# A change to a kernel

A Trainium2 kernel in raw Bass. Each change is traced through the code before it is run; then its result is given, and at the end why.

## The inputs

From the reference program:

~~~python
D_MODEL = 1024
BATCH = 1
SEQ = 512
DEPTH = 1
D_MIX = D_MODEL
D_A = D_MIX // 2
D_B = D_MIX - D_A
CHUNK = 128
H_A = 4
HD_A = D_A // H_A
H_B = 4
HD_B = D_B // H_B
CONV_W = 31
D_FF = 4 * D_MODEL
IN_COLS = 2 * D_A + 2 * D_B
EPS = 1e-6
HEAD_DIM = 64
DSA_HEADS = 8
DIFF_HEADS = 4
DIFF_DIM = 64
IDX_HEADS = 8
IDX_DIM = 64
TOPK_MAX = 256
D_FF_2 = 4 * D_MODEL
ROPE_THETA = 10000.0
Q_BLOCK = 128
NEG = -1e30
DSA_W = DSA_HEADS * HEAD_DIM
DIFF_W = DIFF_HEADS * 2 * DIFF_DIM
MIX_W = DSA_W + DIFF_W
IN_SIZES = (DSA_W, DSA_W, DSA_W,
            IDX_HEADS * IDX_DIM, IDX_DIM, IDX_HEADS,
            DIFF_W, DIFF_W, DIFF_W)
IN_COLS_2 = int(sum(IN_SIZES))
SPLIT_POINTS = tuple(int(v) for v in np.cumsum(IN_SIZES)[:-1])
f32 = jnp.float32
_drawn_inputs = setup_inputs
def setup_inputs(seed=0):
    out = dict(first_inputs(seed))
    for name, value in second_inputs(seed + 1).items():
        if name != "x":
            out[name + "_2"] = value
    return out
def setup_inputs(seed=0):
    import zlib
    import numpy as np
    out = dict(_drawn_inputs(seed))
    spreads = {}
    factors = {'sgu_ln_g': 9.54,
     'sgu_ln_b': 23.607,
     'conv_ln_b': 3.391,
     'g_post_mix_2': 3.989,
     'g_pre_mlp_2': 12.617,
     'g_post_mlp_2': 45.136,
     'g_diff_sub_2': 12.129,
     'lambda_q1_2': 43.528,
     'lambda_k1_2': 200.0,
     'lambda_q2_2': 2.781,
     'sgu_b': 3.059}
    for name, (base, spread) in spreads.items():
        noise = np.random.default_rng([zlib.crc32(name.encode()), seed]).standard_normal(out[name].shape)
        drawn = base * np.exp(spread * noise) if base else spread * noise
        out[name] = __import__('jax').numpy.asarray(drawn.astype(out[name].dtype))
    for name, factor in factors.items():
        out[name] = (out[name] * factor).astype(out[name].dtype)
    return out
~~~

## The kernel

This version passes the check below. Parts that the changes do not touch are left out, as marked.

~~~python
from contextlib import ExitStack
import math
import numpy as np
import concourse.bass as bass
from concourse import mybir
F32 = mybir.dt.float32
F32R = mybir.dt.float32r
ALU = mybir.AluOpType
ACT = mybir.ActivationFunctionType
P = 128
D = 1024
S = 512
KT = D // P
TB = S // P
FF = 4 * D
FT = FF // P
FH = FT // 2
TAPS = 31
PAD = TAPS - 1
POOL_TAPS = 16
TAP_ROOM = 4
STARTED = (1, 3)
HEADS = 8
HD = 64
TOPK = 128
DIFF_HEADS = 4
EPS = 1e-6
NEG = -1e30
TAKEN = -3e38
LAM_INIT = 0.8 - 0.6 * math.exp(0.0)
# ... lines 31 to 37 stand in the diff
PLAIN = 8
C_GLU = 0
C_V = C_GLU + 8
C_U = C_V + 4
C_OUT1 = C_U + 4
C_FF1 = C_OUT1 + 8
C_IDXK = C_FF1 + 4 * FH
C_QI = C_IDXK + 1
C_QD = C_QI + 4
C_KD = C_QD + 4
C_VD = C_KD + 4
C_VA = C_VD + 4
C_QK = C_VA + 4
C_OUT2 = C_QK + 8
C_FF2 = C_OUT2 + 8
CHUNKS = C_FF2 + 4 * FH
E_V, E_U, E_OUT1 = 8, 12, 16
E_FF1 = E_OUT1 + 16
E_P2 = E_FF1 + 2 * FH
E_VD = E_P2 + 13
E_VA = E_VD + 4
E_QK = E_VA + 4
E_OUT2 = E_QK + 8
E_FF2 = E_OUT2 + 16
TURNED_NORMS = (0, 5, 13)
DIFF_TILES = DIFF_HEADS * TB
PAIRS = HEADS // 2
TILES = DIFF_TILES + PAIRS * TB
SPREAD_AT = {14: 0, 15: 1, 19: 2, 20: 3}
HIGH_AT = {16: 0, 17: 1, 19: 2, 20: 3}
PIECES = {19: 1, 20: 1, 21: 1, 27: 2, 30: 2, 31: 2, 32: 2}
OUT2_BANKS = (0, 6, 2, 3)
X1_BANKS = (4, 5, 6, 3)
QK_BANKS = (0, 1, 2, 0, 1, 2, 0, 2)
QK_EVICTED = (0, 0, 0, 1, 2, 3, 4, 6)
MOVES_AFTER = {C_QK + 10: 6, C_QK + 12: 7, C_QK + 13: 8, C_QK + 15: 9}
def part_at(n):
    if n < 10:
        return (n + 2) // 2, n % 2 * 4, n % 2 * 4 + 4
    if n < 13:
        return 6, (n - 10) * 3, min((n - 9) * 3, 8)
    return 7, (n - 13) * 2, (n - 12) * 2
def pieces_at(n):
    if n < min(PIECES):
        return range(0)
    first = sum(PIECES.get(m, 3) for m in range(min(PIECES), n))
    return range(first, first + PIECES.get(n, 3))
def tile_of(n):
    if n < DIFF_TILES:
        return True, n // TB, n % TB
    return False, (n - DIFF_TILES) // TB, n % TB
LATER = slice(P, S)
def rope_tokens(g):
    return LATER if g < 2 else slice(0, S)
def score_columns(n):
    tb = n % TB
    return slice(P, 3 * P) if tb == 1 else slice(0, (tb + 1) * P)
def turns_to(n):
    return n + 1 if n < DIFF_TILES else DIFF_TILES + 2 * (n - DIFF_TILES + 1)
def turns_of(n):
    return range(1 if n < DIFF_TILES else 2)
COLS = {}
_at = 0
for _name, _n in (("norm1", 8), ("norm2", 8), ("final", 8), ("pre_mix", 8), ("post_mix", 8),
                  ("pre_mlp", 8), ("conv_b", 4), ("conv_g", 4), ("conv_lb", 4),
                  ("diff_g", 1), ("sgu_g", 4), ("sgu_lb", 4), ("conv_w", 4 * TAPS)):
    COLS[_name] = _at
    _at += _n
NCOLS = _at
ROW_BS, ROW_LAM = 0, S
NROWS = S + 4 * HD
PAIR_RUNS = ((C_FF1 + PLAIN, PLAIN, FH // 2 - PLAIN // 2), (C_FF1 + 2 * FH, FH, FH // 2),
             (C_FF2 + PLAIN, 2 * FH + PLAIN, FH // 2 - PLAIN // 2),
             (C_FF2 + 2 * FH, 3 * FH, FH // 2))
ROW_ORDER = ((0, 1, 2, 3), (1, 2, 3, 0))
def pairs_of(run):
    first = sum(count for _, _, count in PAIR_RUNS[:run])
    return range(first, first + PAIR_RUNS[run][2])
def run_of(p):
    return next(run for run in range(len(PAIR_RUNS)) if p in pairs_of(run))
# ... lines 118 to 125 left out
def evacuations(f):
    return E_FF1 + f if f < 2 * FH else E_FF2 + f - 2 * FH
def square_bank(p):
    return 3 if p in (pairs_of(2)[-1], pairs_of(3)[-1]) else 5
def build(nc, a):
    ctx = ExitStack()
    with ctx:
# ... lines 133 to 150 left out
        wh = [sb(f"wh{i}", [P, 1024], F32R) for i in range(SLOTS)]
# ... lines 152 to 154 left out
        uh = sb("uh", [P, FH, S], F32R)
        ul_at = place[0]
        ul = sb("ul", [P, FH, S], F32R)
        ident = sb("ident", [P, P])
        ones = sb("ones", [P, P])
        center = sb("center", [P, P])
        mask = sb("mask", [P, S])
# ... lines 162 to 194 left out
        half = FH // 2 * S * 4
# ... lines 196 to 242 left out
        bank = [ctx.enter_context(nc.psum_tensor(f"bank{i}", [P, S], F32)) for i in range(8)]
# ... lines 244 to 260 left out
        high_ready, split_ready, chunk_done = sem("high_ready"), sem("split_ready"), sem("chunk_done")
# ... lines 262 to 325 left out
        def _(sp):
# ... lines 327 to 335 left out
            def load_rounds(first, last):
                with sp.Fori(first, last) as i:
                    for c in range(SLOTS):
                        sp.wait_ge(split_ready, i * SLOTS + (c - SLOTS + 1))
                        sp.dma_start(raw[c][:], stream[bass.ds(i * SLOTS + c, 1), :, :].rearrange("a p n -> (a p) n")
                                     ).then_inc(raw_loaded[c], 16)
            def load(n):
                sp.wait_ge(split_ready, n - SLOTS + 1)
# ... lines 344 to 368 left out
            load_range(C_FF1 + FH + SLOTS, C_FF1 + 2 * FH + SLOTS)
            load_behind_pairs(1)
            load_range(C_FF1 + 3 * FH + SLOTS, moving * SLOTS)
# ... lines 372 to 376 left out
            load_range((moving + 3) * SLOTS, C_FF2 + PLAIN + SLOTS)
            load_behind_pairs(2)
            load_range(C_FF2 + FH + SLOTS, C_FF2 + 2 * FH + SLOTS)
            load_behind_pairs(3)
            load_range(C_FF2 + 3 * FH + SLOTS, CHUNKS)
# ... lines 382 to 394 left out
        def _(pool):
            nc.gpsimd.memset(ident[:], 0.0).then_inc(consts_ready, 1)
            nc.gpsimd.memset(mask[:], 0.0).then_inc(consts_ready, 1)
# ... lines 398 to 403 left out
            nc.gpsimd.affine_select(out=mask[:, S - P:], in_=mask[:, S - P:], compare_op=ALU.is_ge, fill=NEG,
                                    base=0, pattern=[[-1, P]], channel_multiplier=1).then_inc(consts_ready, 1)
            nc.gpsimd.memset(ones[:], 1.0).then_inc(consts_ready, 1)
# ... lines 407 to 410 left out
            def high(c):
                nc.gpsimd.tensor_scalar(wh[c][:], raw[c][:], 1.0, 1.0, ALU.mult, ALU.mult).then_inc(high_ready, 1)
            def low(c):
                nc.gpsimd.tensor_tensor(wl[c][:], raw[c][:], wh[c][:].bitcast(F32), ALU.subtract
                                        ).then_inc(split_ready, 1)
            pool.wait_ge(half_loaded, 16)
            for i in range(4):
                quarter = slice(256 * i, 256 * i + 256)
                if i < 2:
                    nc.gpsimd.tensor_scalar(wh[0][:, quarter], raw[0][:, quarter], 1.0, 1.0, ALU.mult, ALU.mult
# ... lines 421 to 425 left out
                nc.gpsimd.tensor_tensor(wl[0][:, quarter], raw[0][:, quarter], wh[0][:, quarter].bitcast(F32),
                                        ALU.subtract).then_inc(half_split if i < 3 else split_ready, 1)
            pool.wait_ge(raw_loaded[1], 16)
            nc.gpsimd.tensor_scalar(wh[1][:, 512:], raw[1][:, 512:], 1.0, 1.0, ALU.mult, ALU.mult).then_inc(high_ready, 1)
# ... lines 430 to 464 left out
            def head_low(h):
                pool.wait_ge(mixb_high, h + 1)
                nc.gpsimd.tensor_tensor(ul[:, 4 + h], tmb[2 + h % 2][:], uh[:, 4 + h].bitcast(F32), ALU.subtract
# ... lines 468 to 509 left out
            def split_pair(p):
                n = chunk_of(p)
                a, b = raw[n % SLOTS], raw[(n + 1) % SLOTS]
                high_a, low_a = wh[slot_of(p, 0)], wl[slot_of(p, 0)]
                high_b, low_b = wh[slot_of(p, 3)], wl[slot_of(p, 3)]
# ... lines 515 to 522 left out
                nc.gpsimd.tensor_tensor(low_a[:, 512:], a[:, 512:], high_a[:, 512:].bitcast(F32), ALU.subtract
                                        ).then_inc(split_ready, 1)
# ... lines 525 to 529 left out
                nc.gpsimd.tensor_tensor(low_b[:, 0:512], b[:, 512:], high_b[:, 0:512].bitcast(F32), ALU.subtract
                                        ).then_inc(split_ready, 1)
# ... lines 532 to 549 left out
            split_rounds((C_FF1 + FH) // SLOTS + 1, (C_FF1 + 2 * FH) // SLOTS)
            split_pairs(1)
            split_rounds((C_FF1 + 3 * FH) // SLOTS + 1, last_round)
# ... lines 553 to 557 left out
            split_rounds(last_round + 1, (C_FF2 + 3) // SLOTS)
            second_round = (C_FF2 + 3) // SLOTS
            for n in range(second_round * SLOTS, second_round * SLOTS + SLOTS):
                split_chunk(n)
                if n == C_FF2 + 3:
                    x4_squares()
            for n in range(second_round * SLOTS + SLOTS, C_FF2 + PLAIN):
                split_chunk(n)
            split_pairs(2)
            for n in range(C_FF2 + FH + SLOTS, C_FF2 + 2 * FH):
                split_chunk(n)
            split_pairs(3)
            for n in range(C_FF2 + 3 * FH + SLOTS, CHUNKS):
# ... lines 571 to 576 left out
        def _(pe):
# ... lines 578 to 582 left out
            def chunk_transposed(s, out, mh, ml, operand=None, tiles0=0, start=True, stop=True, hooks={},
                                 tokens=slice(0, S)):
                for k in range(8):
# ... lines 586 to 588 left out
                    last = three(out, wh[s][:, ks], wl[s][:, ks], mh[:, tiles0 + k, tokens], ml[:, tiles0 + k, tokens],
# ... lines 590 to 593 left out
            def group_natural(n0, b0, before, between=()):
                for j in range(4):
                    s = (n0 + j) % SLOTS
                    pe.wait_ge(split_ready, n0 + j + 1)
                    for t in range(TB):
# ... lines 599 to 602 left out
                        for kk in range(2):
                            k = 2 * j + kk
                            ws = slice(kk * 512, kk * 512 + 512)
                            mm(out, xh[:, k, ts], wh[s][:, ws], start=k == 0, stop=False)
                            mm(out, xh[:, k, ts], wl[s][:, ws], start=False, stop=False)
                            last = mm(out, xl[:, k, ts], wh[s][:, ws], start=False, stop=k == 7)
# ... lines 609 to 613 left out
            def high_halves(n0, banks, tiles0, evacuated_before):
                for tokens in (EARLY, LATE):
# ... lines 616 to 619 left out
                    for c, b in enumerate(banks):
                        s = (n0 + c) % SLOTS
                        if tokens is EARLY:
                            pe.wait_ge(split_ready, n0 + c + 1)
                            pe.wait_ge(evacuated, evacuated_before + c + 1)
                        mm(bank[b][:, tokens], wh[s][:, 0:P], xh[:, 0, tokens], start=tokens is EARLY, stop=False)
                        mm(bank[b][:, tokens], wl[s][:, 0:P], xh[:, 0, tokens], start=False, stop=False)
            def several(n0, banks, tiles0, between=None, evacuated_before=None, lag=0, begun=0):
                for turn in range(8 + lag * (len(banks) - 1)):
                    for c, b in enumerate(banks):
                        k = turn - lag * c
# ... lines 631 to 637 left out
                        if k == (4 if n0 + c == 0 else 0):
                            pe.wait_ge(split_ready, n0 + c + 1)
                        if k == 0 and evacuated_before is not None:
                            pe.wait_ge(evacuated, evacuated_before + c + 1)
                        mm(bank[b][:], wh[s][:, ks], xh[:, k], start=k == 0, stop=False)
                        mm(bank[b][:], wl[s][:, ks], xh[:, k], start=False, stop=False)
                    for c, b in enumerate(banks):
                        k = turn - lag * c
                        if not 0 <= k < 8:
                            continue
                        s = (n0 + c) % SLOTS
                        if k < begun:
                            pe.wait_ge(x4_half_low, 1)
                        pe.wait_ge(xl_ready, tiles0 + k + 1)
                        last = mm(bank[b][:], wh[s][:, k * P:k * P + P], xl[:, k], start=False, stop=k == 7)
                        if k == 7:
                            last.then_inc(chunk_done, 1)
                    if between is not None:
                        between(turn)
            def norm_sums(i, src, which, ready, count, src2=None):
                if i >= 1:
                    pe.wait_ge(bc_used, i)
                pe.wait_ge(ready, count)
                for t in range(TB):
                    if i in TURNED_NORMS:
                        last = nc.tensor.transpose(NB[:, t * P:t * P + P], src[:, t * P:t * P + P], ident[:])
                    else:
                        last = mm(NB[:, t:t + 1], src[:, t * P:t * P + P], inv[:, which:which + 1],
                                  start=True, stop=True)
                if src2 is not None:
                    for t in range(TB):
                        last = mm(NB[:, 4 + t:5 + t], src2[:, t * P:t * P + P], inv[:, which:which + 1],
                                  start=True, stop=True)
                last.then_inc(sums_done, 1)
            def head_sums(h):
                at = 4 * (h % 2)
                if h == 0:
                    pe.wait_ge(bc_used, 8)
                elif h == 2:
                    pe.wait_ge(bc_used, 10)
                pe.wait_ge(head_sq, 5 + h)
                pe.wait_ge(eps_scaled, h + 1)
                mm(NB[:, at:at + TB], ident[:], scaled_eps[:, TB * h:TB * h + TB], start=True, stop=False)
                for t in range(TB):
                    last = mm(NB[:, at + t:at + t + 1], sq[h % 2][:, t * P:t * P + P], inv[:, 1:2],
                              start=False, stop=t == TB - 1)
                last.then_inc(sums_done, 1)
            def norm_sums_last(i, count):
                pe.wait_ge(bc_used, i)
                mean = inv[:, 0:1].to_broadcast([P, P])
                pe.wait_ge(sq_added, count - 1)
                for t in range(TB):
                    mm(NB[:, t * P:t * P + P], ss[:, t * P:t * P + P], mean, start=t == 0, stop=False)
                pe.wait_ge(half_square, 1)
                for t in range(TB):
                    if t == 2:
                        pe.wait_ge(sq_ready, count)
                    last = mm(NB[:, t * P:t * P + P], sq[1][:, t * P:t * P + P], mean, start=False, stop=t == TB - 1)
                last.then_inc(sums_done, 1)
            def spread(out, r):
                for t in range(TB):
                    last = nc.tensor.transpose(out[:, t * P:t * P + P], r[:, t:t + 1].to_broadcast([P, P]), ident[:])
                return last
            def norm_spread(i):
                pe.wait_ge(rn_ready, i + 1)
                r = rn1[:] if i == 6 else rn[:, 4:8] if i in (9, 11) else rn[:, 0:4]
                spread(NB, r).then_inc(bc_done, 1)
            def conv_center(h):
                if h:
                    pe.wait_ge(cm_ready, h)
                pe.wait_ge(conv_merged, h + 1 + h // 3)
                mm(bank[4][:], center[:], conv_p[:] if h == 3 else conv_o[:, h % 2], start=True, stop=True
                   ).then_inc(centered, 1)
            def mix_tokens(h):
                if h == 0:
                    pe.wait_ge(v_normed, TB)
                pe.wait_ge(evacuated, E_U + h + 1)
                for c in range(TB):
                    last = mm(bank[h][:, c * P:c * P + P], vg[:, c, h * P:h * P + P], sguw[:, h],
                              start=True, stop=True)
                last.then_inc(mixed, 1)
            def mix_weight_sums():
                pe.wait_ge(sguw_masked, 1)
                pe.wait_ge(bc_used, 1)
                mm(NB[:], ones[:], sguw[:].rearrange("p a b -> p (a b)"), start=True, stop=True).then_inc(mix_sums, 1)
            def first_head_sums():
# ... lines 724 to 731 stand in the diff
                    if k == 6:
                        pe.wait_ge(split_ready, 1)
                    elif k % 2 == 0:
                        pe.wait_ge(half_split, k // 2 + 1)
                    pe.wait_ge(xh_ready, k + 1)
                    mm(bank[0][:], wh[0][:, ks], xh[:, k], start=k == 0, stop=False)
                    mm(bank[0][:], wl[0][:, ks], xh[:, k], start=False, stop=False)
                    pe.wait_ge(xl_ready, k + 1)
                    last = mm(bank[0][:], wh[0][:, ks], xl[:, k], start=False, stop=k == KT - 1)
                last.then_inc(chunk_done, 1)
            def chunk_highs_first(c, between=None):
                if c == 1:
                    pe.wait_ge(scalar_high, 1)
                else:
                    pe.wait_ge(high_ready, c + 1)
                for k in range(KT):
                    ks = slice(k * P, k * P + P)
                    if c == 1 and k == 4:
                        pe.wait_ge(high_ready, 2)
                    mm(bank[c][:], wh[c][:, ks], xh[:, k], start=k == 0, stop=False)
                    mm(bank[c][:], wh[c][:, ks], xl[:, k], start=False, stop=False)
                if between is not None:
                    between()
                pe.wait_ge(split_ready, c + 1)
                for k in range(KT):
                    last = mm(bank[c][:], wl[c][:, k * P:k * P + P], xh[:, k], start=False, stop=k == KT - 1)
                last.then_inc(chunk_done, 1)
            pe.wait_ge(zeros_ready, 1)
            for _ in range(2):
                mm(bank[1][:], tmp[0][:, 0:P], tmp[0][:], start=True, stop=True)
            first_chunk()
            chunk_highs_first(1)
            chunk_highs_first(2, lambda: norm_sums(0, ss, 0, sq_added, KT))
            pe.wait_ge(split_ready, 4)
            chunk_transposed(3, bank[3][:], xh, xl, hooks={1: lambda: norm_spread(0)})
            for n in range(C_GLU + 4, C_V):
                pe.wait_ge(split_ready, n + 1)
                pe.wait_ge(evacuated, n - 3)
                chunk_transposed(n % SLOTS, bank[n % 4][:], xh, xl)
                if n == C_GLU + 5:
                    mix_weight_sums()
            group_natural(C_V, 0, E_V - 4, between=(lambda: conv_center(0), first_head_sums, lambda: norm_spread(1)))
            for m in range(4):
                n = C_U + m
                pe.wait_ge(split_ready, n + 1)
                pe.wait_ge(evacuated, n - 3)
                chunk_transposed(n % SLOTS, bank[m][:], xh, xl)
                if m:
                    mix_tokens(m - 1)
            mix_tokens(3)
            conv_center(1)
            def out1_highs(o, ks):
                n = C_OUT1 + o // 2
                if o % 2 == 0:
                    pe.wait_ge(split_ready, n + 1)
                if o < 4:
                    pe.wait_ge(mixa_low, o + 1)
                else:
                    pe.wait_ge(evacuated, E_OUT1 + o - 3)
                for k in ks:
                    pe.wait_ge(mixa_high, k + 1)
                    ws = slice(k * 256 + o % 2 * P, k * 256 + o % 2 * P + P)
                    mm(bank[o % 4][:], wh[n % SLOTS][:, ws], uh[:, k], start=k == 0, stop=False)
                    mm(bank[o % 4][:], wl[n % SLOTS][:, ws], uh[:, k], start=False, stop=False)
            def out1_lows(o):
                n = C_OUT1 + o // 2
                for k in range(4):
                    pe.wait_ge(mixa_low, k + 1)
                    ws = slice(k * 256 + o % 2 * P, k * 256 + o % 2 * P + P)
                    last = mm(bank[o % 4][:], wh[n % SLOTS][:, ws], ul[:, k], start=False, stop=k == 3)
                last.then_inc(chunk_done if o % 2 else first_even_done, 1)
            def out1_heads(o, ks):
                for k in ks:
                    c, i = divmod(3 * o + k, 8)
                    n = C_OUT1 + 4 + c
                    pe.wait_ge(split_ready, n + 1)
                    if k == 0:
                        pe.wait_ge(evacuated, E_OUT1 + o + 5)
                    pe.wait_ge(mixb_low, k + 1)
                    ws = slice(i * P, i * P + P)
                    last = three(bank[o % 4][:], wh[n % SLOTS][:, ws], wl[n % SLOTS][:, ws],
                                 uh[:, 4 + k], ul[:, 4 + k], k == 0, k == 2)
# ... lines 814 to 817 left out
            def out1_last(o):
                n = C_OUT1 + 7
                if o == 0:
                    pe.wait_ge(split_ready, n + 1)
# ... lines 822 to 827 left out
                last = three(bank[X1_BANKS[o % 4]][:], wh[n % SLOTS][:, ws], wl[n % SLOTS][:, ws], uh[:, 7], ul[:, 7],
# ... lines 829 to 856 left out
            def feed_first(c0, e0, xl0, i, squares, between=None):
                together = 3
                if c0 == C_FF2:
                    high_halves(c0, range(together), xl0, e0 - 4)
                several(c0, range(together), xl0, between, evacuated_before=e0 - 4, begun=c0 == C_FF2)
                pe.wait_ge(xl_ready, xl0 + KT)
                for c in range(together, PLAIN):
                    pe.wait_ge(split_ready, c0 + c + 1)
# ... lines 865 to 867 left out
            def product(out, slot, part, mh, ml):
                for k in range(4):
                    ks = slice(512 * part + k * P, 512 * part + k * P + P)
                    last = three(out, wh[slot][:, ks], wl[slot][:, ks], mh(k), ml(k), k == 0, k == 3)
                return last
            def pair(p):
# ... lines 874 to 878 left out
                pe.wait_ge(split_ready, n + 1)
# ... lines 880 to 922 left out
                pe.wait_ge(split_ready, n + 2)
# ... lines 924 to 929 left out
            def feed_forward(h, c0):
# ... lines 931 to 934 left out
                else:
                    pe.wait_ge(evacuated, evacuations(2 * FH - 1))
                dn0 = c0 + 2 * FH * h + FH
                for c in range(4):
                    o, kk = divmod(c, 2)
                    pe.wait_ge(split_ready, dn0 + c + 1)
                    if kk == 0 and h:
                        pe.wait_ge(down_out, 8 * h + o - 1)
                    chunk_transposed((dn0 + c) % SLOTS, bank[4 + o][:], uh, ul, tiles0=8 * kk,
                                     operand=(ul_ready, h * FH + 8 * kk) if o == 0 else None,
                                     start=kk == 0, stop=kk == 1, hooks={0: spread_kept} if c == h == 0 else {})
                with pe.Fori(1, 4) as r:
                    for c in range(4):
                        o, kk = divmod(c, 2)
                        pe.wait_ge(split_ready, r * 4 + (dn0 + c + 1))
                        if kk == 0:
                            pe.wait_ge(down_out, r * 2 + (8 * h + o - 1))
                        chunk_transposed((dn0 + c) % SLOTS, bank[4 + o][:], uh, ul, tiles0=8 * kk,
                                         start=kk == 0, stop=kk == 1)
            feed_first(C_FF1, E_FF1, KT, 5, 2 * KT, lambda turn: out1_last(4 + turn) if turn < 4 else None)
            feed_forward(0, C_FF1)
            feed_forward(1, C_FF1)
            def project(n, u, operand=None, hooks={}, tokens=slice(0, S)):
                pe.wait_ge(split_ready, n + 1)
# ... lines 959 to 1022 left out
            def turn(n):
# ... lines 1024 to 1061 left out
            def out2_part(o, k, slot, out):
                pe.wait_ge(xl_ready, 3 * KT + (k + 4) % 8 + 1)
                ws = slice(k % 4 * 256 + o % 2 * P, k % 4 * 256 + o % 2 * P + P)
                return three(out[:], wh[slot][:, ws], wl[slot][:, ws], xh[:, k], xl[:, k], k % 4 == 0, k % 4 == 3)
            def out2_piece(piece):
                o, k = divmod(piece, 4)
                n = C_OUT2 + o // 2
                if k == 0:
                    if o % 2 == 0:
                        pe.wait_ge(split_ready, n + 1)
# ... lines 1072 to 1080 left out
            def project_part(c, k0, k1):
                out, slot = bank[QK_BANKS[c]], (C_QK + c) % SLOTS
                if k0 == 0:
                    pe.wait_ge(split_ready, C_QK + c + 1)
                    pe.wait_ge(evacuated, E_QK + QK_EVICTED[c])
                for k in range(k0, k1):
                    ks = slice(k * P, k * P + P)
                    last = three(out[:], wh[slot][:, ks], wl[slot][:, ks], xh[:, k], xl[:, k], k == 0, k == 7)
                if k1 == 8:
                    last.then_inc(chunk_done, 1)
            def step(n):
# ... lines 1092 to 1101 left out
                if 0 <= n < TILES:
                    turn(n)
# ... lines 1104 to 1117 left out
            def out2(m, ks):
                n = C_OUT2 + 4 + m
                pe.wait_ge(split_ready, n + 1)
# ... lines 1121 to 1140 left out
            keep_warm(WARM_MIDDLE)
            def rows_group(n0, h, d):
# ... lines 1143 to 1145 left out
                for j in range(tail):
                    n = n0 + j
                    s = n % SLOTS
                    pe.wait_ge(split_ready, n + 1)
                    if j == 0 and d == 1:
                        pe.wait_ge(evacuated, E_FF2 + (h + 1) * FH)
                    for t in order:
# ... lines 1153 to 1161 left out
                        for kk in range(2):
                            f = 2 * j + kk
                            ws = slice(kk * 512, kk * 512 + 512)
                            if d == 0 and t == 0:
                                pe.wait_ge(ul_ready, 2 * FH + h * FH + f + 1)
                            mm(out, uh[:, f, ts], wh[s][:, ws], start=f == 0, stop=False)
                            mm(out, uh[:, f, ts], wl[s][:, ws], start=False, stop=False)
                            last = mm(out, ul[:, f, ts], wh[s][:, ws], start=False, stop=f == 15)
# ... lines 1170 to 1172 left out
                for t in range(TB):
                    ts = slice(t * P, t * P + P)
                    for j in range(tail, 8):
                        s = (n0 + j) % SLOTS
                        pe.wait_ge(split_ready, n0 + j + 1)
                        for kk in range(2):
                            f = 2 * j + kk
                            ws = slice(kk * 512, kk * 512 + 512)
                            mm(bank[t][:], uh[:, f, ts], wh[s][:, ws], start=False, stop=False)
                            mm(bank[t][:], uh[:, f, ts], wl[s][:, ws], start=False, stop=False)
                            last = mm(bank[t][:], ul[:, f, ts], wh[s][:, ws], start=False, stop=f == 15)
                    if tail < 8:
                        last.then_inc(rows_done, 1)
            for h in range(2):
                if h == 0:
                    feed_first(C_FF2, E_FF2, 4 * KT, 13, 6 * KT)
                for p in pairs_of(2 + h):
                    pair(p)
                for d in range(2):
                    rows_group(C_FF2 + 2 * FH * h + FH + 8 * d, h, d)
        @block.scalar
        def _(act):
# ... lines 1195 to 1222 left out
            for k in range(KT):
                act.wait_ge(x_loaded[k], 16)
                A(xh[:, k], x[:, k], ACT.Copy, scale=col("norm1", k)).then_inc(xh_ready, 1)
                if k == 3:
                    act.wait_ge(raw_loaded[0], 16)
                    A(wh[0][:, 512:], raw[0][:, 512:], ACT.Copy).then_inc(high_ready, 1)
            act.wait_ge(raw_loaded[1], 16)
            A(wh[1][:, 0:512], raw[1][:, 0:512], ACT.Copy).then_inc(scalar_high, 1)
# ... lines 1231 to 1352 left out
            def sum_round(p, i):
# ... lines 1354 to 1359 left out
                A(wh[slot_of(p, role)][:, 512 * part:512 * part + 512], bank[7 - made % 2][:], ACT.Copy
# ... lines 1361 to 1366 left out
            def raise_tile(p, i):
# ... lines 1368 to 1371 left out
                A(uh[:, f % FH], pair_buffer(p, i), ACT.Square).then_inc(uh_ready, 1)
# ... lines 1373 to 1418 left out
            act.wait_ge(chunk_done, C_FF1 + 3 * FH)
# ... lines 1420 to 1589 left out
            plain_tiles(C_FF2, 2 * FH, 13, 4, pairs_of(2)[0], "pre_mlp")
# ... lines 1591 to 1599 left out
            act.wait_ge(chunk_done, C_FF2 + 2 * FH)
            pair_tiles(3)
            act.wait_ge(chunk_done, C_FF2 + 3 * FH)
# ... lines 1603 to 1629 left out
        def _(dve):
# ... lines 1631 to 1739 left out
            def head_low(h):
                dve.wait_ge(mixb_high, h + 1)
                dve.wait_ge(mixb_low, h)
                V.tensor_tensor(ul[:, 4 + h], bank[4][:], uh[:, 4 + h].bitcast(F32), ALU.subtract
# ... lines 1744 to 1761 left out
            def shifted_mix(h):
# ... lines 1763 to 1765 left out
                V.scalar_tensor_tensor(out=out, in0=out, scalar=col("sgu_g", h),
                                       in1=mix_shift[:, h].unsqueeze(1).to_broadcast([P, TB, P]),
# ... lines 1768 to 1772 left out
            def gated_low(h):
                dve.wait_ge(mixa_high, h + 1)
                V.tensor_tensor(ul[:, h], bank[h][:], uh[:, h].bitcast(F32), ALU.subtract).then_inc(mixa_low, 1)
# ... lines 1776 to 1940 left out
            def weight_rest(p, i):
# ... lines 1942 to 1945 left out
                V.tensor_tensor(wl[slot][:, at], bank[7 - made % 2][:], wh[slot][:, at].bitcast(F32), ALU.subtract
# ... lines 1947 to 1981 left out
            def rest_of_tile(f, src):
                dve.wait_ge(square_ready, f + 1)
                V.tensor_tensor(ul[:, f % FH], src, uh[:, f % FH].bitcast(F32), ALU.subtract).then_inc(ul_ready, 1)
# ... lines 1985 to 2046 left out
            for k in range(KT):
                scaled_down(k, C_FF1 + FH, 0)
# ... lines 2049 to 2059 left out
            for k in range(KT):
                scaled_down(k, C_FF1 + 3 * FH, 8)
                low_part(k, x[:, k], fgp[:, k:k + 1])
                if k == 0:
                    dve.wait_ge(uh_ready, 2 * FH)
# ... lines 2065 to 2126 left out
            def index_scores(i0):
                for i in range(i0, i0 + 4):
# ... lines 2129 to 2140 left out
                    if h == HEADS - 1:
                        dve.wait_ge(score_step, i + 1)
                        link(V.tensor_tensor(work[:, tb, N - P:N], work[:, tb, N - P:N], mask[:, S - P:], ALU.add))
# ... lines 2144 to 2181 left out
            for _ in range(TOPK // 8 - 3):
# ... lines 2183 to 2187 left out
            def shift(n):
                diff, h, tb = tile_of(n)
                N = (tb + 1) * P
                m = mask[:, S - N:] if diff or tb == 0 else work[:, tb, 0:N]
# ... lines 2192 to 2352 left out
            plain_run(C_FF2, 13, 4, pairs_of(2)[0], "pre_mlp")
# ... lines 2354 to 2370 left out
            for t in range(TB):
                rows_out(C_FF2 + FH, 0, t)
# ... lines 2373 to 2381 left out
            for i, t in enumerate(ROW_ORDER[1]):
                rows_out(C_FF2 + FH + 8, 3, i)
# ... lines 2384 to 2387 left out
            for t in range(TB):
                rows_out(C_FF2 + 3 * FH, 6, t)
# ... lines 2390 to 2419 left out
def kernel(**inputs):
# ... lines 2421 to 2437 left out
    def feed_forward(w_up, w_down, lay):
        up, dn = tiles(w_up, P).reshape(2, FH, P, 1024), lay(w_down)
# ... lines 2440 to 2482 left out
~~~

## The check

Each version is built for the chip and then run in the instruction-level simulator with its race detector on. The run must end, and the outputs must be finite and agree with the reference within bounds. A version can fail by a data race, a semaphore race, a deadlock, NaN or inf, wrong values, a read of memory that it has not written, or a refusal by the build. The simulator fills memory that was never written with NaN and refuses most reads of bytes that still belong to an earlier tile.

## Change 1, to the kernel above

~~~diff
--- before.py
+++ after.py
@@ -31,7 +31,7 @@
 IDX_SCALE = (8 ** -0.5) * (64 ** -0.5)
 ATT_SCALE = 64 ** -0.5
 SLOTS = 4
-WARM_MIDDLE = 2
+WARM_MIDDLE = 12
 Q = S // 2
 EARLY = slice(0, Q)
 LATE = slice(Q, S)
@@ -724,8 +724,12 @@
                 pe.wait_ge(mix_shifts, 4)
                 norm_sums(1, sq[0], 1, head_sq, 1)
             def keep_warm(turns):
-                for _ in range(turns):
-                    mm(bank[0][:], ones[:], mask[:], start=True, stop=True)
+                moved = ul[:, FH - 1]
+                for turn in range(turns):
+                    source = (moved, moved.rearrange("p (a b) -> p b a", b=2), moved.rearrange("p (a b) -> p b a", a=2),
+                              moved[:, 0:1].to_broadcast([P, S]), moved.rearrange("p (a b) -> p b a", b=16),
+                              moved.rearrange("p (a b) -> p b a", a=16))[turn // 2]
+                    mm(bank[0][:], ul[:, FH - 2, 0:P], source, start=True, stop=True)
             def first_chunk():
                 for k in range(KT):
                     ks = slice(k * P, k * P + P)
~~~

### Trace

1. The diff, hunk by hunk.
- Hunk 1: `WARM_MIDDLE` goes from 2 to 12. Its printed use is `keep_warm(WARM_MIDDLE)` on TensorE, after `out2` is defined and before `feed_first(C_FF2, ...)`.
- Hunk 2: `keep_warm` still writes `bank[0][:]` with `start=True, stop=True`. The stationary operand changes from `ones[:]` (F32) to `ul[:, FH - 2, 0:P]` (F32R). The moving operand changes from `mask[:]` to one of six views of `ul[:, FH - 1]` (F32R), chosen by `turn // 2`. No semaphore is added or removed.

2. Indices. FT = 4096 / 128 = 32 and FH = 16, so the operands are tile 14 (columns 0 to 127) and tile 15 of `ul`, shape [128, 16, 512]. Turns 0 and 1 take index 0, turns 6 and 7 index 3, turns 10 and 11 index 5. The tuple has six entries, so 12 turns fit. No other call of `keep_warm` is printed.

3. Shapes of the views, in element steps along a partition of 512.
- Index 0: step 1, count 512.
- Index 1 (`b=2`, "p b a"): [2, 256], steps 1 and 2.
- Index 2 (`a=2`): [256, 2], steps 1 and 256.
- Index 3: column 0 broadcast, step 0, count 512.
- Index 4 (`b=16`): [16, 32], steps 1 and 16.
- Index 5 (`a=16`): [32, 16], steps 1 and 32.
Each covers 512 elements, and the furthest offset is 511, for example 255 + 256 for index 2. Dim 0 remains the partition, as the Trainium skill page "SBUF — State Buffer" requires. The output is 512 fp32 values, one bank. Nothing runs out of bounds.

4. Are the operands legal? Both sit in SBUF and both are F32R. The down projection feeds `ul` tiles as the moving operand through `chunk_transposed(..., uh, ul, ...)`, and `mm(out, ul[:, f, ts], wh[s][:, ws], ...)` uses a 128-column slice as the stationary one, so the dtype pairing is accepted. New are F32R moving patterns whose innermost step is 2, 256, 0, 16 or 32. The Trainium skill does not say whether an F32R matmul allows those steps. The body of `mm` is left out. This suspicion stays open: a refusal at build is possible, though no printed line shows one.

5. Who writes tiles 14 and 15 first? `rest_of_tile` writes `ul[:, f % FH]` and increments `ul_ready`. In the first feed-forward f runs 0 to 31: tile 14 is written at f = 14 and 30, tile 15 at f = 15 and 31. In `feed_forward(1, C_FF1)`, `operand=(ul_ready, h * FH + 8 * kk)` for o = 0, kk = 1 has base 24 and covers tiles 8 to 15, so at k = 7 the count reaches 32 if the wait is base + k + 1. That wait line is left out, but the down product of tile 15 depends on it. TensorE therefore has both writes behind it before `keep_warm`.

6. Do those bytes still belong to `ul`? `ul_at = place[0]` and `half = FH // 2 * S * 4` = 16384 bytes suggest that second-layer buffers are placed over `ul`. Tiles 14 and 15 are bytes 28672 to 32767 of its 32768, in the upper half. The allocation lines are left out. If an attention buffer covers that range, the read would meet another tile's data, or race with a late write. The printed lines neither show nor exclude it.

7. Can the next writer overtake the reads? The second feed-forward rewrites tile 14 at f = 46 and tile 15 at f = 47, after `dve.wait_ge(square_ready, f + 1)`. That square derives from up-projection matmuls in `pair(p)`, issued after `keep_warm`. The Trainium skill page "PSUM — Partial Sum Buffer" states that matmuls start and complete in program order, so a later matmul's increment implies the warm reads finished. Closed.

8. `bank[0]`. The first warm matmul stands where it stood, behind the same waits, so earlier readers of the bank are ordered as before. The ten extra writes precede `high_halves`, whose `start=tokens is EARLY` clears the bank's written-bits; the EARLY matmul overwrites columns 0 to 255, and the first LATE matmul finds clear bits and overwrites 256 to 511. Readers wait on `chunk_done` from later matmuls. The warm products reach no output.

9. Values and waits. Tiles 14 and 15 hold low parts, `src - uh`, small and finite; their products cannot overflow, unlike the old `NEG` mask sums. The removed lines carried no wait or increment, so counts are unchanged and no cycle forms.

10. Forecast. No printed line yields a certain fault. The possible ones, in order met, are a build refusal of the strided or broadcast F32R moving operand (step 4), then a stale-tile read through aliasing (step 6). The riskiest access is the read of `ul[:, FH - 1]`, closed against its writer by `operand=(ul_ready, h * FH + 8 * kk)` and against its rewrite by `dve.wait_ge(square_ready, f + 1)`. The version is expected to pass, with modest confidence.

Verdict before the run: it passes the check (chance of passing: 52 in 100).

### Result

The version read memory that it had not written, or went out of bounds.

~~~text
RuntimeError: Attempt to read data for sbuf tensor ul_65 (id: 22) accessed memory that's potentially conflicting with
  - probs4_123 (line 137, 
~~~

## Trying a fix

Step 6 left this open. The message names `ul_65`, the buffer `keep_warm` reads as `ul[:, FH - 1]` and `ul[:, FH - 2, 0:P]`, and `probs4_123` as conflicting; it is cut after "line 137". The warm products need sources outside that storage: `ones` and `mask`, as before the change.

~~~diff
--- before.py
+++ after.py
@@ -725,10 +725,10 @@
                 norm_sums(1, sq[0], 1, head_sq, 1)
             def keep_warm(turns):
-                moved = ul[:, FH - 1]
+                moved = mask[:]
                 for turn in range(turns):
                     source = (moved, moved.rearrange("p (a b) -> p b a", b=2), moved.rearrange("p (a b) -> p b a", a=2),
                               moved[:, 0:1].to_broadcast([P, S]), moved.rearrange("p (a b) -> p b a", b=16),
                               moved.rearrange("p (a b) -> p b a", a=16))[turn // 2]
-                    mm(bank[0][:], ul[:, FH - 2, 0:P], source, start=True, stop=True)
+                    mm(bank[0][:], ones[:], source, start=True, stop=True)
             def first_chunk():
                 for k in range(KT):
~~~

`ones` and `mask` were the sources at this same place in the passing kernel, so their bytes were written and readable there. The twelve turns and six views stay, and each view still covers 512 elements of `mask`. Sums of `NEG` stay near -1e32 and finite, and `high_halves` overwrites them. The new risks are strided F32 patterns and a left-out later writer over `mask` that the ten extra reads could meet; both look small. Chance of passing: 88 in 100.

The patched version passed the check.

The run confirms that `ones` and `mask` can be read at all twelve turns; it was not run on a chip and does not test the old operands one at a time. The patch cures the fault for the check and gives up the F32R sources in `ul`. "each view still covers 512 elements of `mask`" is false for turns 6 and 7, where `moved[:, 0:1].to_broadcast([P, S])` repeats one element per partition 512 times.

## Why change 1 failed

The rule comes from the check: most reads of bytes that still belong to another tensor are refused. Here `keep_warm` reads `ul` after the attention phase, and the message reports that the bytes read conflict with `probs4_123`. The lines that place and write that buffer are left out, so the overlap is known from the message and not from printed code. Before the change, `keep_warm` read `ones` and `mask`, and the printed reads of `ul` in `rows_group` follow a fresh write, as in `pe.wait_ge(ul_ready, 2 * FH + h * FH + f + 1)`.

The product is discarded: `start=tokens is EARLY` clears the bank's written-bits and later matmuls overwrite, as the Trainium skill page "PSUM — Partial Sum Buffer" states.

On a chip. Only the checker objects to this; by the code and the pages no harm to the result on a chip follows (not run).

The trace in hindsight. Step 6 asked the right question and could not close it, since the allocations are left out. Step 10 went wrong: it called the read "closed against its writer by `operand=(ul_ready, h * FH + 8 * kk)`". That wait orders the first feed-forward's write and says nothing about who occupied the bytes during attention. The saved `ul_at = place[0]`, together with tiles 14 and 15 having no printed use between the two feed-forwards, pointed to reuse and should have weighed against a pass.

Step 9, "Tiles 14 and 15 hold low parts", was assumed; at least part of what `keep_warm` read conflicts with another buffer. Its "unlike the old `NEG` mask sums" is false too: 127 × 1e30 is about 1.3e32, finite in fp32, and the patched version passes with such sums.

Step 4's build refusal did not occur: the failing version was built and reached the simulator. The patched version keeps the six view shapes, over the F32 `mask`. The counts in steps 2 and 7 hold. Step 3's "Each covers 512 elements" is false for index 3, which reads one element per partition 512 times; this has no part in the failure.

To carry over. When a read, even one whose result is discarded, is pointed at a buffer whose storage may be shared (`ul_at` was the hint here), check which tensor owns those bytes at that point. A wait on an earlier phase's write does not show that the bytes still belong to that name.
